# A change to a kernel

A Trainium2 kernel in raw Bass. Each change is traced through the code before it is run; then its result is given, and at the end why.

## The inputs

From the reference program:

~~~python
D_MODEL = 1024
BATCH = 1
SEQ = 1024
DEPTH = 1
DEC_BATCH = 8
DEC_SEQ = 1
PAST_LEN = 8192
PAGE_SIZE = 128
MLA_HEADS = 8
MLA_NOPE = 64
MLA_ROPE = 32
MLA_VDIM = 64
Q_LORA = 384
KV_LORA = 256
HG_HEADS = 4
HG_DK = 128
HG_DV = 128
HG_CHUNK = 32
MLA_WIDTH = MLA_HEADS * MLA_VDIM
HG_QK = HG_HEADS * HG_DK
HG_WIDTH = HG_HEADS * HG_DV
MIX_WIDTH = MLA_WIDTH + HG_WIDTH
OFF_CKV = Q_LORA
OFF_KR = OFF_CKV + KV_LORA
OFF_HG = OFF_KR + MLA_ROPE
IN_COLS = OFF_HG + 2 * HG_QK + 2 * HG_WIDTH
MEM_TOKENS = 256
MEM_HEADS = 4
MEM_HDIM = 128
D_FF = 2816
CONV_W = 3
Q_BLOCK = 128
ROPE_BASE = 10000.0
EPS = 1e-6
kernel_name = 'hybrid_mla_hgrn2_decode_step'
~~~

The reference program's inputs, by name, type and shape:

~~~text
x_prompt: float32 [1, 1024, 1024]
x_sample: float32 [8, 1, 1024]
mem_prompt: float32 [1, 256, 1024]
cache_ckv: float32 [1, 640, 128, 256]
cache_krope: float32 [1, 640, 128, 32]
page_table: int32 [8, 64]
cache_mem_k: float32 [1, 8, 256, 4, 128]
cache_mem_v: float32 [1, 8, 256, 4, 128]
state_hgrn: float32 [1, 8, 4, 128, 128]
state_conv: float32 [1, 8, 2, 2816]
norm_mix: float32 [1, 1024]
w_in: float32 [1, 1024, 2720]
norm_q: float32 [1, 384]
norm_kv: float32 [1, 256]
w_uq: float32 [1, 384, 8, 96]
w_uk: float32 [1, 256, 8, 64]
w_uv: float32 [1, 256, 8, 64]
hg_lb_raw: float32 [2, 512]
norm_hg: float32 [1, 128]
w_out: float32 [1, 1024, 1024]
norm_memx: float32 [1, 1024]
norm_mem: float32 [1, 1024]
w_mq: float32 [1, 1024, 4, 128]
w_mk: float32 [1, 1024, 4, 128]
w_mv: float32 [1, 1024, 4, 128]
w_mo: float32 [1, 4, 128, 1024]
norm_ffn: float32 [1, 1024]
w_up: float32 [1, 1024, 5632]
conv_w: float32 [1, 3, 2816]
conv_b: float32 [1, 2816]
w_down: float32 [1, 2816, 1024]
norm_final: float32 [1024]
~~~

## The kernel

This version passes the check below. Parts that the changes do not touch are left out, as marked.

~~~python
from contextlib import ExitStack
import numpy as np
import concourse.bass as bass
from concourse import mybir
ALU = mybir.AluOpType
ACT = mybir.ActivationFunctionType
AX = mybir.AxisListType.X
F32 = mybir.dt.float32
F32R = mybir.dt.float32r
I32 = mybir.dt.int32
U32 = mybir.dt.uint32
P = 128
# ... lines 13 to 15 left out
NT = T // P
# ... lines 17 to 22 left out
H = 8
# ... lines 24 to 54 left out
def build_program(nc, i, o):
    ctx = ExitStack()
    with ctx:
# ... lines 58 to 132 left out
        QK4, = place(A0, A1, ("QK4", [P, H // 2, 4, TT], F32))
# ... lines 134 to 138 left out
        ckl1 = at("ckl1", [P, TT], F32R, A0 + (2 * H - 1) * TT * 4)
# ... lines 140 to 146 left out
        rc1, rk1, KRT0, KPT0, KPT1, qlatR, qlat, qr = place(
            XT0, W0, *page(1), ("KRT0", [P, 512], F32), *[(f"KPT{n}", [P, 1024], F32) for n in (0, 1)],
            ("qlatR", [P, 2 * KV * 2, NS, H], F32), ("qlat", [P, KV, NS, H], F32), ("qr", [P, NS, H], F32))
# ... lines 150 to 158 left out
        wukT = at("wukT", [P, H, KVL], F32, XT0 + (GP * (KVL + ROPE) + 512) * 4)
# ... lines 160 to 164 left out
        nMx, snew, wnew, expd = dsm[0:NS, 104:136], dsm[0:NS, 136:144], dsm[0:NS, 168:200], dsm[0:NS, 200:328]
# ... lines 166 to 236 left out
        trig_in, wuv_in, ckv_out, kr_out = sem("trig_in"), sem("wuv_in"), sem("ckv_out"), sem("kr_out")
# ... lines 238 to 241 left out
        def use(key, banks, by):
            before = [last_of[b] for b in banks if b in last_of]
            stream = "r" if by[0] == "r" else "d"
            nth[stream] += 1
            nth[by] += 1
            uses[key] = (nth[stream], banks, by, nth[by], before, stream)
            for b in banks:
                last_of[b] = (by, nth[by])
# ... lines 250 to 260 left out
        def emptied(eng, key):
            eng.wait_ge(freed[uses[key][2]], uses[key][3])
# ... lines 263 to 267 left out
        def scores_of(n):
            q, b = units[n][0], uses[("S", n)][1][0]
# ... lines 270 to 292 left out
        for p2 in range(H // 2):
            job(("un", p2), KQ, [(64 * n, cols(w_uq, h * QK, h * QK + NOPE)) for n, h in enumerate((2 * p2, 2 * p2 + 1))])
# ... lines 295 to 298 left out
        for p2 in range(H // 2):
            job(("uk", p2), KV, [(0, cols(w_uk, p2 * P, p2 * P + P))])
# ... lines 301 to 321 left out
            f0, f1 = FPARTS[n][0], FPARTS[n][-1] + 1
            job(("down", n, c), f1 - f0, [(0, cols(w_down[f0 * P:f1 * P], c * P, c * P + P))])
        for kind, what in ffn_order():
            if kind == "up":
                for m, name in enumerate(("a", "b")):
                    job((name, what), KD, [(0, cols(w_up, m * FF + what * P, m * FF + what * P + P))])
                    if what in (NF - 3, NF - 2):
                        down_job(last, 2 * (what - NF + 3) + m)
            elif what[0] < last or what[1] >= 4:
                down_job(*what)
        def in_last(name):
            return name[0] == "down" and name[1] == last
        ring_jobs = [j for j in range(len(jobs)) if not in_last(jobs[j][0])]
        ring_place = {j: n for n, j in enumerate(ring_jobs)}
        def wtile(ring, at_, k):
            return ring[at_ % 2][:, 0:k * P].rearrange("p (k m) -> p k m", k=k)
        def weights(j):
            name, k = jobs[j][0], jobs[j][1]
            if in_last(name):
                c = name[2]
                if c < 4:
                    return lasth[c][:, :, :], lastl[c][:, :, :]
                home, part = (ring_place[job_no[("a", NF - 1)]] + (c - 4) // 2) % 2, slice(512 * (c % 2), 512 * (c % 2) + 512)
                return tuple(ring[home][:, part].rearrange("p (k m) -> p k m", k=4) for ring in (whi, wlo))
            return wtile(whi, ring_place[j], k), wtile(wlo, ring_place[j], k)
        hi_before, ss_before, a_, b_ = {}, {}, 0, 0
        for name, n in (("mix", KD), ("q", KQ), ("memx", KD), ("mem", KD), ("ffn", KD), ("final", KD)):
            hi_before[name], ss_before[name] = a_, b_
            a_, b_ = a_ + n, b_ + (1 if name == "mix" else n - 1)
        X_ACT = (0, 2, 4, 6, 7, 8)
        for n in range(NT + 1):
            if n == 4:
                use("cst", [2], "v")
            for half in range(2):
                use(("x", n, half), [(2 * n + half) % 8], "s" if half == 0 and n in X_ACT else "v")
        use("scv", [2], "v")
        use("idx", [0], "v")
        rec_bank = [0]
        def use_rec(key, by):
            rec_bank[0] ^= 1
            use(key, [6 + rec_bank[0]], by)
        def plan_recurrence(h):
            use_rec(("tk", h, 0), "rs"), use_rec(("tk", h, 1), "rs")
            use_rec(("a", h, 0), "rv")
            use_rec(("tv", h, 0), "rs"), use_rec(("tv", h, 1), "rs")
            use_rec(("a", h, 1), "rv")
            for half in range(2):
                for c in range(4):
                    use_rec(("u", h, half, c), "rs")
            use_rec(("ts", h), "rv")
            use_rec(("o", h, 0), "rv")
            use_rec(("ot", h, 0), "rv")
            use_rec(("sk", h, 0), "rv"), use_rec(("sk", h, 1), "rv")
            use_rec(("so", h, 0), "rv"), use_rec(("so", h, 1), "rv")
            use_rec(("o", h, 1), "rv")
            use_rec(("ot", h, 1), "rv")
            use_rec(("sot", h), "rv")
        for h in range(HG):
            for name in ("f", "g", "q", "i"):
                use_dense((name, h))
                if (name, h) == ("f", 0):
                    use_stat("stat_mix")
            plan_recurrence(h)
        for name in (("cq", 0), ("cq", 1), ("cq", 2), ("ckv", 0)):
            use_dense(name)
        use_stat("stat_q")
        use_dense(("ckv", 1))
        use_dense("kr")
        use_dense(("un", 0), "s")
        use("stat_kv", [6, 7], "s")
        use_dense(("un", 1), "s")
        use(("stat_kv", "samples"), [6], "s")
        for p2 in range(2, H // 2):
            use_dense(("un", p2), "s")
        for g in range(2):
            use_dense(("ur", g)), use_dense(("us", g))
        for p2 in range(H // 2):
            use_dense(("uk", p2), "s")
        rows_out = [("ckvo", 0), ("ckvo", 2), ("ckvo", 4), ("ckvo", 6), "kro", "ckvs", "krs"]
        for n in range(NT):
# ... lines 402 to 411 stand in the diff
        value_bank = {n: 6 + k % 2 for k, n in enumerate(value_units)}
        def value_unit(n):
            return n if n in value_bank else n + 1
        def turn_bank(n, half):
            return 4 + (n % 2 if units[n][0] < 2 else half)
        def plan_s(n):
            use(("S", n), [2 * (n % 2)] if units[n][0] < 2 else [2 * (n % 2), 2 * (n % 2) + 1], "es")
        plan_s(0), plan_s(1)
        for n, (q, heads) in enumerate(units):
            if n + 2 < len(units):
                plan_s(n + 2)
            for half in range(1 if q < 2 else 2):
                use(("pt", n, half), [turn_bank(n, half)], "sv"[half])
            if n - 1 in value_bank:
# ... lines 426 to 440 stand in the diff
        def turned(n):
            return PTr[buffer_of(n)]
        def plan_parts(g):
            use(("pp", g, 0), [0, 1], "s")
            use(("pp", g, 1), [2, 3], "s")
        plan_parts(0)
        use(("ps", 0), [4], "s")
        for g in range(GT):
            use(("gpt", g), [7], "s")
            if g + 1 < GT:
                plan_parts(g + 1)
            else:
                use("m1", [4], "v")
                use("m2", [0], "v")
            use(("go", g), [6], "s")
            if g + 1 < GT:
                use(("ps", g + 1), [4 + (g + 1) % 2], "s")
        use("fin", [6, 7], "v")
        use("lt", [6], "v")
        use("oT", [7], "v")
        for c in range(KD):
            use_dense(("out", c))
        for h in range(MH):
            if h in (1, 2):
                for half in range(2):
                    use(("mx", h - 1, half), [6 + half], "sv"[half])
            use_dense(("mq", h))
            if h == 0:
                use_stat("stat_memx")
        use("stat_mem", [6], "s")
        for n, name in enumerate(("mk", "mv")):
            for h in range(MH):
                use((name, h), [(4 * n + h) % 6], "v")
        for m in range(2):
            use(("mko", m), [6 + m], "s")
        for m in range(2):
            use(("mvt", m), [m], "s")
        use("qs", [2], "v")
        munits = [(q, hp) for q in range(NT) for hp in range(MH // 2)]
        def plan_ms(n):
            use(("ms", n), [n % 2], "ms")
        plan_ms(0), plan_ms(1)
        for n in range(len(munits)):
            if n + 2 < len(munits):
                plan_ms(n + 2)
            use(("mpt", n), [2 + n % 2], "s")
            if n:
                use(("mpo", n - 1), [4 + (n - 1) % 2], "v")
            if n == 12:
                use("sct", [6], "s")
            elif n == 13:
                use("spt", [7], "v")
            elif n == 14:
                use("spv", [6, 7], "v")
        use(("mpo", len(munits) - 1), [4 + (len(munits) - 1) % 2], "v")
        use("spo", [0], "v")
        sample_at = {4 + b: b for b in range(NS)}
        for c in range(KD):
            use_dense(("mo", c))
        for kind, what in ffn_order():
            if kind == "up":
                use_dense(("a", what))
                if what == 0:
                    use_stat("stat_ffn")
                use_dense(("b", what))
            elif what[0] < last:
                use_dense(("down", *what))
        end_banks, end_uses = [*uses[("a", NF - 1)][1], 6, 7, *uses[("b", NF - 1)][1]], [0]
        def use_end(key, by):
            use(key, [end_banks[end_uses[0] % 8]], by)
            end_uses[0] += 1
        def plan_y(n):
            use_end(("y", n, 0), "s"), use_end(("y", n, 1), "v")
        for c in range(KD):
            use_end(("end", 0, c), "v")
        for f in range(0, NF, 4):
            use_end(("tail", f), "s")
        for cc in (1, 2):
            for c in range(KD):
                use_end(("end", cc, c), "v")
# ... lines 521 to 562 left out
        def _(sp):
# ... lines 564 to 574 left out
            for j in range(2, len(jobs)):
                load_weight(sp, j)
                if j == job_no[("out", 1)]:
                    sp.dma_start(wuv[:, :, :], cols(w_uv, 0, H * VD)).then_inc(wuv_in, 16)
# ... lines 579 to 590 left out
                if j == job_no[("uk", H // 2 - 1)]:
                    sp.wait_ge(rstd_new, 3)
                    sp.dma_start(wuk[:, :, :], cols(w_uk, 0, H * NOPE)).then_inc(wuk_in, 16)
# ... lines 594 to 616 left out
                if j == job_no[("us", 1)]:
                    sp.wait_ge(rstd_new, 3)
                    sp.dma_start(wuv[:, :, :], cols(w_uv, 0, H * VD)).then_inc(wuv_in, 16)
# ... lines 620 to 627 left out
            for sm, n in ((sb_out, HG), (hst_out, HG), (ckv_out, 2), (kr_out, 2), (mk_out, 1), (mv_out, 1), (tail_out, 2), (cs_out, 1)):
# ... lines 629 to 639 left out
        def _(gp):
# ... lines 641 to 659 left out
            def load_pages(g):
                if g == 0:
                    emptied(gp, "idx")
                    gp.wait_ge(xt_out, 16)
                    gp.wait_ge(w_split, job_no[("uk", H // 2 - 1)] + 1)
                    full(gp, ("uk", H // 2 - 1))
                elif 2 <= g < SLOTS - 1:
                    full(gp, ("S", pair_end[g - 2]))
                elif g == SLOTS - 1:
                    full(gp, ("po", len(units) - 1))
# ... lines 670 to 695 left out
        def _(pe):
# ... lines 697 to 835 left out
                elif slot == 14:
                    hg_out(h, 0)
                elif slot == 19:
                    hg_turn_out(h, 0)
                elif slot == 20:
                    hg_sample_update(h)
                elif slot == 23:
                    hg_sample_out(h)
                elif slot == 26:
                    hg_out(h, 1)
                elif slot == 30:
                    hg_turn_out(h, 1)
                elif slot == 31:
                    hg_sample_turn_out(h)
            for h in range(HG):
                for n, name in enumerate(("f", "g", "q", "i")):
                    dense((name, h), XH, XL, mix_ready, then=lambda t: recurrence(h - 1, 8 * n + t) if h
                          else sample_sums("mix") if (name, t) == ("g", 0) else None)
                    if (name, h) == ("f", 0):
                        prompt_sums("mix")
            for n, name in enumerate((("cq", 0), ("cq", 1), ("cq", 2), ("ckv", 0))):
                dense(name, XH, XL, mix_ready, then=lambda t: recurrence(HG - 1, 8 * n + t))
            dense(("ckv", 1), XH, XL, mix_ready, then=lambda t: prompt_sums("q") if t == 2 else sample_sums("q") if t == 4 else None)
            dense("kr", XH, XL, mix_ready)
            def q_ready(t):
                pe.wait_ge(lo_done, hi_before["q"] + t + 1)
            for p2 in range(H // 2):
                dense(("un", p2), cqh, cql, q_ready, then=lambda t: prompt_sums("kv") if (p2, t) == (1, 0) else sample_sums("kv") if (p2, t) == (2, 0) else None)
            for g in range(2):
                dense(("ur", g), cqh, cql, q_ready)
                dense(("us", g), cqh, cql, q_ready)
            for p2 in range(H // 2):
                dense(("uk", p2), ckh, ckl, lambda t: pe.wait_ge(kv_lo, t + 1))
            pe.wait_ge(wuv_in, 16)
            for n in range(NT):
                key = ("v", n)
                begin(key)
                for c in range(KV):
                    ins = pe.matmul(bank(key), ckvT[:, c, n * P:n * P + P], wuv[:, c, :], start=(c == 0), stop=(c == KV - 1))
                end(ins)
                if n < 4:
                    turn(("ckvo", 2 * n), [ckvT[:, c, m * P:m * P + P] for m in (2 * n, 2 * n + 1) for c in range(KV)])
                elif n == 4:
                    begin("kro")
                    for m in range(NT):
                        ins = pe.transpose(bank("kro")[:, m * ROPE:m * ROPE + ROPE], trig[96:P, m * P:m * P + P], ident[96:P, 96:P])
                    end(ins)
                elif n == 5:
                    turn("ckvs", [ckvT[:, c, T:TT] for c in range(KV)])
                elif n == 6:
                    begin("krs")
                    end(pe.transpose(bank("krs")[0:NS, 0:ROPE], trig[96:P, T:TT], ident[96:P, 96:P]))
            def attention_scores(n):
                q, heads = units[n]
                key = ("S", n)
                begin(key)
                w = (q + 1) * P
                for hh, h in enumerate(heads):
                    for c0 in range(0, w, 512):
                        c1 = min(w, c0 + 512)
                        if len(heads) == 1:
                            out = bank(key, c0 // 512)[:, 0:c1 - c0]
                        else:
                            out = scores_of(n)[:, hh, 0:w]
                        ins = pe.matmul(out, q_of(h)[0:QK, q * P:q * P + P], k_of(h)[0:QK, c0:c1], start=True, stop=True)
                end(ins)
            def turn_probabilities(n):
                q, heads = units[n]
                pe.wait_ge(p_new, n + 1)
                if len(heads) == 1:
                    for half in range(2):
                        turn(("pt", n, half), [Pr[n % 2][:, m * P:m * P + P] for m in range(4 * half, min(q + 1, 4 * half + 4))])
                else:
                    tiles = [[Pr[n % 2][:, 512 * hh + m * P:512 * hh + m * P + P] for m in range(q + 1)] for hh in range(2)]
                    if q < 2:
                        turn(("pt", n, 0), tiles[0] + tiles[1])
                    else:
                        for hh in range(2):
                            turn(("pt", n, hh), tiles[hh])
            def pair_values(n):
# ... lines 916 to 923 stand in the diff
                    for hh, h in enumerate(heads):
                        r = 64 * hh
                        ins = pe.matmul(PS[r:r + 64, uses[key][1][0], 0:P], V[:, m, h * VD:h * VD + VD], turned(n)[:, 4 * hh + m, :],
                                        start=(m == 0), stop=(m == q), skip_group_check=True)
                end(ins)
            def attention_values(n):
                q, (h,) = units[n]
                key = ("po", n)
                begin(key)
                for m in range(q + 1):
                    for hh in range(2):
                        if m % 4 == 0:
                            emptied(pe, ("pt", n + hh - 1, m // 4))
                        r, c = 64 * hh, (h - 1 + hh) * VD
                        ins = pe.matmul(PS[r:r + 64, uses[key][1][0], 0:P], V[:, m, c:c + VD], turned(n + hh - 1)[:, m, :],
# ... lines 939 to 944 stand in the diff
                    attention_values(n)
            def latent_queries(n):
                if n == 2:
                    pe.wait_ge(wuk_in, 16)
                    pe.wait_ge(xt_out, 16)
                if 2 <= n < 4:
                    for m in (2 * n - 4, 2 * n - 3):
                        turn(("wk", m), [wuk[:, c, (2 * m + hh) * NOPE:(2 * m + hh + 1) * NOPE] for hh in range(2) for c in range(KV)])
                elif n == 4:
                    begin("qlat")
                    for m in range(4):
                        emptied(pe, ("wk", m))
                    for c in range(KV):
                        for h in range(H):
                            ins = pe.matmul(bank("qlat")[:, c * 64 + h * NS:c * 64 + h * NS + NS], wukT[0:NOPE, h, c * P:c * P + P],
                                            small[0:NOPE, 24 + h * NS:24 + h * NS + NS], start=True, stop=True)
                    end(ins)
                elif n == 5:
                    begin("snew")
                    emptied(pe, "qlat")
                    for c in range(KV):
                        pe.matmul(bank("snew")[0:NS, 0:64], small[:, 8 * c:8 * c + 8], qlat[:, c, :, :].rearrange("p b h -> p (b h)"),
                                  start=(c == 0), stop=False, skip_group_check=True)
                    end(pe.matmul(bank("snew")[0:NS, 0:64], krs0, qr[0:ROPE, :, :], start=False, stop=True, skip_group_check=True))
                    turn("ckvn", [small[:, 8 * c:8 * c + 8] for c in range(KV)])
            emptied(pe, ("uk", H // 2 - 1))
            pe.wait_ge(krk_new, 1)
            pe.wait_ge(q_new, 2)
            attention_scores(0)
            attention_scores(1)
            for n in range(len(units)):
                if n + 2 < len(units):
                    attention_scores(n + 2)
                turn_probabilities(n)
                if n - 1 in value_bank:
                    unit_values(n - 1)
                latent_queries(n)
            unit_values(len(units) - 1)
            def part_scores(g):
                begin(("pp", g, 0)), begin(("pp", g, 1))
                b, kr = g // NG, KRT[g % 2][:, :]
                pe.wait_ge(kr_turned, g + 1)
                for r in range(4):
                    q4 = slice(32 * r, 32 * r + 32)
                    pe.matmul(PS[0:H, r, :], qr[q4, b, :], kr[q4, :], start=True, stop=False, skip_group_check=True,
                              tile_position=(32 * r, 0))
                def slice_of(s):
                    n, l = (s - 1) // 2, (s - 1) % 2
                    return qlatR[:, 2 * n + l, b, :], KPT[(4 * g + n) % KSLOTS][:, l * 512:l * 512 + 512]
                for s in range(1, 8):
                    q, kp = slice_of(s)
                    j = 32 * (s % 4)
                    if s % 2:
                        pe.wait_ge(kp_turned, 5 * g + (s + 1) // 2)
                    for r in range(4):
                        q4 = slice(32 * r, 32 * r + 32)
                        ins = pe.matmul(PS[j:j + H, r, :], q[q4, :], kp[q4, :], start=(s < 4), stop=(s in (6, 7)), skip_group_check=True,
                                        tile_position=(32 * r, j))
                if g:
                    turn_weights(g - 1)
                pe.wait_ge(kp_turned, 5 * g + 5)
                q, kp = slice_of(8)
                for r in range(4):
                    q4 = slice(32 * r, 32 * r + 32)
                    for c in range(2):
                        ins = pe.matmul(PS[32 * c:32 * c + H, r, 256 * c:256 * c + 256], q[q4, :], kp[q4, 256 * c:256 * c + 256],
                                        start=False, stop=True, skip_group_check=True, tile_position=(32 * r, 32 * c))
                    if r % 2:
                        end(ins)
            def sum_scores(g):
                key = ("ps", g)
                begin(key)
                for half in range(2):
                    emptied(pe, ("pp", g, half))
                    for j in range(4):
                        ins = pe.matmul(PS[32 * j:32 * j + 32, uses[key][1][0], 256 * half:256 * half + 256].rearrange("p (r c) -> p r c", r=2), sel32[:, :],
                                        pieces[:, 2 * half:2 * half + 2, j * P:j * P + P], start=(half == 0), stop=(half == 1), skip_group_check=True)
                end(ins)
            def turn_weights(g):
                emptied(pe, ("ps", g))
# ... lines 1025 to 1084 left out
            for p2 in range(H // 2):
                for c in range(KV):
                    ins = pe.matmul(bank("oT")[:, p2 * 16:p2 * 16 + 16], wuv[:, c, p2 * P:p2 * P + P], lat[:, c, :, 2 * p2:2 * p2 + 2],
# ... lines 1088 to 1234 left out
        def _(act):
# ... lines 1236 to 1410 left out
            def nope_out(p2):
                key = ("un", p2)
                full(act, key)
                act.activation(by3(q_of(2 * p2)[0:NOPE, :]), chunks(key, 0, 64), ACT.Copy, scale=SCALE)
                act.activation(by3(q_of(2 * p2 + 1)[0:NOPE, :]), chunks(key, 64, P), ACT.Copy, scale=SCALE).then_inc(freed["s"], 1)
# ... lines 1416 to 1419 left out
            def keys_out(p2):
                key = ("uk", p2)
                full(act, key)
                act.activation(by3(k_of(2 * p2)[0:NOPE, :]), chunks(key, 0, 64), ACT.Copy)
                act.activation(by3(k_of(2 * p2 + 1)[0:NOPE, :]), chunks(key, 64, P), ACT.Copy).then_inc(freed["s"], 1)
            nope_out(0)
            rstd_columns("kv", RB2[:, :], KVL, lambda: nope_out(1))
            for p2 in range(2, H // 2):
                nope_out(p2)
# ... lines 1429 to 1436 left out
            rope_keys(range(4, H)).then_inc(krk_new, 1)
# ... lines 1438 to 1442 left out
            act.dma_start(o["krope_prompt"][0, 0].rearrange("(n p) r -> p n r", p=P), kro[:, 0:NT, :]).then_inc(kr_out, 16)
            act.dma_start(o["krope_sample"][0, :, 0], kro[0:NS, NT, :]).then_inc(kr_out, 16)
            emptied(act, "ckvs")
            act.dma_start(o["ckv_prompt"][0, 0].rearrange("(n p) l -> p n l", p=P), ckvo[:, :, :]).then_inc(ckv_out, 16)
            act.dma_start(o["ckv_sample"][0, :, 0], ckvos[:, :]).then_inc(ckv_out, 16)
            def exp_scores(n):
                q, heads = units[n]
                w = (q + 1) * P
                act.wait_ge(p_max, n + 1)
                if n >= 2:
                    full(act, ("pt", n - 2, 0 if units[n - 2][0] < 2 else 1))
# ... lines 1454 to 1467 left out
            def values_out(n):
                q, heads = units[n]
# ... lines 1470 to 1474 left out
            for n, (q, heads) in enumerate(units):
                key = ("pt", n, 0)
                m = min(q + 1, 4)
                if n == 1:
                    act.wait_ge(kr_out, 32)
                    act.wait_ge(ckv_out, 32)
# ... lines 1481 to 1488 left out
                if n + 2 < len(units):
# ... lines 1490 to 1492 left out
                if n in (2, 3):
                    act.wait_ge(xt_out, 16)
                    m = 2 * n - 4
                    copy_out(("wk", m), wukT[0:NOPE, 2 * m:2 * m + 2, :].rearrange("p h l -> p (h l)"), bank(("wk", m))[0:NOPE, :])
            values_out(len(units) - 1)
# ... lines 1498 to 1519 left out
            for g in range(GT):
# ... lines 1521 to 1528 left out
                else:
                    cat_high(0), cat_high(1)
                    act.wait_ge(c_new, 1)
                    act.activation(wnew[:, 0:H], wnew[:, 0:H], ACT.Exp).then_inc(c_exp, 1)
# ... lines 1533 to 1653 left out
        def _(ve):
# ... lines 1655 to 1923 left out
            for k in range(KQ):
                ve.tensor_tensor(cqr[:, k, :], cqr[:, k, :], RB2[:, :], ALU.mult).then_inc(cq_new, 1)
            scaled(("ckv", 1), ckvT[:, 1, :], RB1[:, :])
            ve.wait_ge(cq_new, KQ)
            for k in range(KQ):
                ve.wait_ge(hi_done, base + k + 1)
                ve.scalar_tensor_tensor(out=cql[:, k, :], in0=cqr[:, k, :], scalar=gains[:, 40 + k:41 + k], in1=cqh[:, k, :],
                                        op0=ALU.mult, op1=ALU.subtract).then_inc(lo_done, 1)
            ve.wait_ge(kv_sq, 2)
            ve.tensor_tensor(SS[:, :], SS[:, :], SQ[:, :], ALU.add).then_inc(kv_sum, 1)
            full(ve, "kr")
            ve.wait_ge(trig_in, 16)
            ve.tensor_tensor(by3(trig[96:P, :]), chunks("kr", 64, 96), by3(trig[0:32, :]), ALU.mult)
            ve.wait_ge(lo_done, hi_before["q"] + KQ)
            take_now(ve.tensor_tensor(by3(cqr[96:P, 2, :]), chunks("kr", 96, P), by3(trig[32:64, :]), ALU.mult))
            step(ve.tensor_tensor(trig[96:P, :], trig[96:P, :], cqr[96:P, 2, :], ALU.add))
            ve.tensor_tensor(trig[96:P, :], trig[96:P, :], RB1[96:P, :], ALU.mult).then_inc(krT_new, 1)
            refine("stat_kv", RB2)
            for c in range(KV):
                ve.scalar_tensor_tensor(out=ckvT[:, c, :], in0=ckvT[:, c, :], scalar=gains[:, 43 + c:44 + c], in1=RB2[:, :],
                                        op0=ALU.mult, op1=ALU.mult).then_inc(kv_new, 1)
            for c in range(KV):
                ve.wait_ge(kv_hi, c + 1)
                ve.tensor_tensor(ckl[c][:, :], ckvT[:, c, :], ckh[:, c, :], ALU.subtract).then_inc(kv_lo, 1)
            ve.wait_ge(trig4_in, 8 * 16)
            ve.wait_ge(krT_new, 1)
            for g in range(2):
                for name, trigs, out in (("ur", cos4, ropeA), ("us", sin4, ropeB)):
                    full(ve, (name, g))
                    take_now(ve.scalar_tensor_tensor(out=by3(out[:, :]), in0=chunks((name, g)), scalar=SCALE, in1=by3(trigs[:, :]),
                                                     op0=ALU.mult, op1=ALU.mult))
                for n in range(4):
                    r = slice(32 * n, 32 * n + 32)
                    ins = ve.tensor_tensor(q_of(4 * g + n)[64:96, :], ropeA[r, :], ropeB[r, :], ALU.add)
                ins.then_inc(q_new, 1)
                ve.wait_ge(q_new, g + 1)
            emptied(ve, ("un", H // 2 - 1))
            ve.tensor_copy(small[:, 0:16].rearrange("p (c b) -> p c b", c=KV), ckvT[:, :, T:TT])
            ve.tensor_copy(small[96:P, 16:24], trig[96:P, T:TT])
            step(ve.tensor_copy(small[0:QK, 24:88].rearrange("p (a c b) -> p a c b", a=H // 2, c=2), QK4[0:QK, :, 0:2, T:TT]))
            for n in range(NT):
                full(ve, ("v", n))
                take(ve.tensor_copy(V[:, n, :], bank(("v", n))))
                if n < 4:
                    key = ("ckvo", 2 * n)
                    full(ve, key)
                    take(ve.tensor_copy(ckvo[:, 2 * n:2 * n + 2, :].rearrange("p n l -> p (n l)"), bank(key)))
                elif n == 5:
                    full(ve, "ckvs")
                    take(ve.tensor_copy(ckvos[:, :], bank("ckvs")[0:NS, 0:KVL]))
            def softmax_max(n):
                q, heads = units[n]
                w = (q + 1) * P
                key = ("S", n)
                full(ve, key)
                if len(heads) == 1:
                    b0 = uses[key][1][0]
                    diagonal = PS[:, b0 + q // 4, (q % 4) * P:(q % 4 + 1) * P]
                    step(ve.tensor_tensor(diagonal, diagonal, causal[:, :], ALU.add))
                    ve.tensor_reduce(small[:, 96 + 2 * (n % 4):97 + 2 * (n % 4)], PS[:, b0:b0 + 2, :].rearrange("p b k -> p (b k)")[:, 0:w], AX, ALU.max,
                                     negate=True).then_inc(p_max, 1)
                else:
                    diagonal, c = scores_of(n)[:, :, q * P:w], 96 + 2 * (n % 4)
                    step(ve.tensor_tensor(diagonal, diagonal, bc(causal[:, :], 1, 2), ALU.add))
                    ve.tensor_reduce(small[:, c:c + 2], scores_of(n), AX, ALU.max, negate=True).then_inc(p_max, 1)
            def softmax_scale(n):
                q, heads = units[n]
                w = (q + 1) * P
                emptied(ve, ("S", n))
                c = 2 * (n % 4)
                if len(heads) == 1:
                    step(ve.reciprocal(small[:, 112 + c:113 + c], small[:, 104 + c:105 + c]))
                    ins = ve.tensor_scalar(Pr[n % 2][:, 0:w], Pr[n % 2][:, 0:w], small[:, 112 + c:113 + c], None, ALU.mult)
                else:
                    step(ve.reciprocal(small[:, 112 + c:114 + c], small[:, 104 + c:106 + c]))
                    for hh in range(2):
                        row = Pr[n % 2][:, 512 * hh:512 * hh + w]
                        ins = ve.tensor_scalar(row, row, small[:, 112 + c + hh:113 + c + hh], None, ALU.mult)
                ins.then_inc(p_new, 1)
            softmax_max(0)
            softmax_max(1)
            softmax_scale(0)
            for n, (q, heads) in enumerate(units):
                if n + 2 < len(units):
                    softmax_max(n + 2)
                if n + 1 < len(units):
                    softmax_scale(n + 1)
                if q >= 2:
                    key = ("pt", n, 1)
                    full(ve, key)
                    if values_before(n) is not None:
                        full(ve, ("po", values_before(n)))
                    m = q + 1 if len(heads) == 2 else q - 3
                    take(ve.tensor_copy(turned(n)[:, 4:4 + m, :].rearrange("p m q -> p (m q)"), bank(key)[:, 0:m * P]))
                if n in (2, 3):
                    m = 2 * n - 3
                    full(ve, ("wk", m))
                    take(ve.tensor_copy(wukT[0:NOPE, 2 * m:2 * m + 2, :].rearrange("p h l -> p (h l)"), bank(("wk", m))[0:NOPE, :]))
                if n == 3:
                    ve.wait_ge(ckv_out, 32)
                    for r in range(4):
                        ve.tensor_copy(qr[32 * r:32 * r + 32, :, :], small[64:96, 24:88].rearrange("p (h b) -> p b h", h=H))
                    ve.tensor_copy(krs0, small[96:P, 16:24])
                elif n == 4:
                    full(ve, "qlat")
                    take_now(ve.tensor_copy(qlat[:, :, :, :], bank("qlat")[:, 0:P].rearrange("p (c h b) -> p c b h", c=KV, h=H)))
                elif 6 <= n < 10:
                    r = n - 6
                    for a in range(4):
                        ve.tensor_copy(qlatR[32 * r:32 * r + 32, a::4, :, :], qlat[32 * a:32 * a + 32, :, :, :])
                elif n == 5:
                    full(ve, "snew")
                    take_now(ve.tensor_tensor(sprod, bank("snew")[0:NS, 0:64].rearrange("p (b h) -> p b h", b=NS), bc(ident[0:NS, 0:NS], 2, H), ALU.mult))
                    step(ve.tensor_reduce(snew, sprod.rearrange("p b h -> p h b"), AX, ALU.add))
                    full(ve, "ckvn")
                    take(ve.tensor_copy(ckvN[:, 0:KVL], bank("ckvn")[0:NS, 0:KVL]))
                    ve.memset(ckvN[:, KVL:KVL + 1], 1.0)
                    ve.memset(wnew, 0.0)
            def turn_rope_keys(g):
                ve.wait_ge(page_in[g % SLOTS], 32 * (g // SLOTS + 1))
                if g >= 2:
                    full(ve, ("pp", g - 2, 1))
                ve.transpose(KRT[g % 2][:, :], rk[g % SLOTS][:, :, :].rearrange("p t r -> p (t r)")).then_inc(kr_turned, 1)
            def turn_key_pair(g, n):
                before = 4 * g + n - KSLOTS
                if before >= 0:
                    full(ve, ("pp", before // 4, 1))
                if n == 3:
                    turn_last_slice(g, 0)
                    return
                ve.transpose(KPT[(4 * g + n) % KSLOTS][:, :].rearrange("p (l t c) -> p l t c", l=2, t=GP),
                             rc[g % SLOTS][:, :, 64 * n:64 * n + 64].rearrange("p t (l c) -> p l t c", l=2)).then_inc(kp_turned, 1)
            def turn_last_slice(g, l):
                ve.transpose(KPT[(4 * g + 3) % KSLOTS][:, 512 * l:512 * l + 512].rearrange("p (t c) -> p t c", t=GP),
                             rc[g % SLOTS][:, :, 192 + 32 * l:224 + 32 * l]).then_inc(kp_turned, 1)
            def group_max(g):
                full(ve, ("ps", g))
                ve.tensor_reduce(nmax[:, g:g + 1], bank(("ps", g)), AX, ALU.max, negate=True).then_inc(g_max, 1)
                if g % NG == NG - 1:
                    b = g // NG
                    ve.wait_ge(g_max, g + 1)
                    ve.tensor_reduce(nmS[:, b:b + 1], nmax[:, NG * b:NG * b + NG], AX, ALU.min).then_inc(seq_w, 1)
            def sequence_total(b):
                ve.wait_ge(seq_wd, b + 1)
                step(ve.tensor_tensor(lprod, lsum[:, NG * b:NG * b + NG], wgt, ALU.mult))
                ve.tensor_reduce(Oacc[:, b, KVL:KVL + 1], lprod, AX, ALU.add).then_inc(seq_l, 1)
            emptied(ve, ("S", len(units) - 1))
            ve.memset(PS[:, 0:4, :], 0.0).then_inc(part_zero, 1)
            turn_rope_keys(0)
            for n in range(3):
                turn_key_pair(0, n)
            full(ve, ("po", len(units) - 1))
            ve.tensor_reduce(sel32[:, :], ident[:, :].rearrange("p (j h) -> p h j", j=4), AX, ALU.add)
            turn_key_pair(0, 3)
            turn_last_slice(0, 1)
            step(ve.memset(Oacc[:, NS - 1, 0:KVL], 0.0))
            for g in range(GT):
                if g + 1 < GT:
                    turn_rope_keys(g + 1)
                    for n in range(4):
                        turn_key_pair(g + 1, n)
                group_max(g)
                if g + 1 < GT:
                    turn_last_slice(g + 1, 1)
            full(ve, "m1")
            step(ve.tensor_reduce(nMx, bank("m1")[0:NS, 0:P].rearrange("p (j h) -> p h j", j=4), AX, ALU.min))
            take_now(ve.scalar_tensor_tensor(out=nMx[:, 0:H], in0=snew, scalar=-1.0, in1=nMx[:, 0:H], op0=ALU.mult, op1=ALU.min))
            ve.tensor_copy(expd.rearrange("p (j h) -> p j h", j=4), bc(nMx, 1, 4)).then_inc(c_diff, 1)
            ve.tensor_tensor(wnew[:, 0:H], snew, nMx[:, 0:H], ALU.add).then_inc(c_new, 1)
# ... lines 2093 to 2118 left out
            for c in range(KV):
                ins = ve.tensor_copy(lat[:, c, :, :].rearrange("p (k j) h -> p k j h", k=2),
                                     bank("lt").rearrange("p (k c j h) -> p c k j h", k=2, c=KV, j=4)[:, c, :, :, 0:H])
# ... lines 2122 to 2309 left out
~~~

## The check

Each version is built for the chip and then run in the instruction-level simulator with its race detector on. The run must end, and the outputs must be finite and agree with the reference within bounds. A version can fail by a data race, a semaphore race, a deadlock, NaN or inf, wrong values, a read of memory that it has not written, or a refusal by the build. The simulator fills memory that was never written with NaN and refuses most reads of bytes that still belong to an earlier tile.

## Change 1, to the kernel above

~~~diff
--- before.py
+++ after.py
@@ -402,10 +402,9 @@
             use(("v", n), [6 if n % 2 == 0 else 3 * (dense_set[0] ^ 1)], "v")
             if n < len(rows_out):
                 use(rows_out[n], [7], "s" if rows_out[n] in ("kro", "krs") else "v")
-        units = [(q, (2 * p2, 2 * p2 + 1)) for q in range(2) for p2 in range(H // 2)]
-        FIRST, pair_end = len(units), []
+        units, pair_end = [], []
         for p2 in range(H // 2):
-            for q in (4, 2, 5, 3, 6, 7):
+            for q in (4, 0, 5, 1, 6, 2, 7, 3):
                 units += [(q, (2 * p2, 2 * p2 + 1))] if q < 4 else [(q, (2 * p2,)), (q, (2 * p2 + 1,))]
             pair_end.append(len(units) - 1)
         value_units = [n for n, (q, heads) in enumerate(units) if heads[-1] % 2]
@@ -426,15 +425,15 @@
                 use(("po", n - 1), [value_bank[n - 1]], "s")
             if 2 <= n < 4:
                 for m in (2 * n - 4, 2 * n - 3):
-                    use(("wk", m), [1 + 2 * (m % 2)], "sv"[m % 2])
+                    use(("wk", m), [7 - m % 2], "sv"[m % 2])
             elif n == 4:
-                use("qlat", [1], "v")
+                use("qlat", [6], "v")
             elif n == 5:
-                use("snew", [3], "v")
-                use("ckvn", [1], "v")
+                use("snew", [7], "v")
+                use("ckvn", [6], "v")
         use(("po", len(units) - 1), [value_bank[len(units) - 1]], "s")
         def buffer_of(n):
-            return n % 2 if n < FIRST else n % 4
+            return n % 2 if n < 4 else n % 4
         def values_before(n):
             before = [m for m in range(n) if buffer_of(m) == buffer_of(n)]
             return value_unit(before[-1]) if before else None
@@ -916,8 +915,6 @@
                 q, heads = units[n]
                 key = ("po", n)
                 begin(key)
-                if n == 0:
-                    emptied(pe, ("v", NT - 1))
                 for hh in range(1 if q < 2 else 2):
                     emptied(pe, ("pt", n, hh))
                 for m in range(q + 1):
@@ -939,6 +936,8 @@
                                         start=(m == 0), stop=(m == q), skip_group_check=True)
                 end(ins)
             def unit_values(n):
+                if n == value_units[0]:
+                    emptied(pe, ("v", NT - 1))
                 if len(units[n][1]) == 2:
                     pair_values(n)
                 else:
~~~

### Trace

1. The diff, in order.
 - Hunk 1 rebuilds `units`. There are now twelve entries per head pair, in the q order 4, 0, 5, 1, 6, 2, 7, 3. `pair_end` and `value_units` change with it, and `FIRST` goes.
 - Hunk 2 moves `wk` to banks 7 and 6, `qlat` to 6, `snew` to 7 and `ckvn` to 6. `buffer_of` uses two buffers only while `n < 4`.
 - Hunk 3 removes the wait on `("v", NT - 1)` from `pair_values`.
 - Hunk 4 puts that wait in `unit_values`, at `value_units[0]`.

2. The unit list.
 - Units 0 and 1 are q=4 with heads 0 and 1. Unit 2 is q=0 with pair (0,1). Units 3 and 4 are q=5 and unit 5 is q=1. Units 6 and 7 are q=6, unit 8 is q=2, units 9 and 10 are q=7, and unit 11 is q=3.
 - The pattern repeats with period 12, for 48 units. The old count was 8 + 4·10 = 48.
 - `pair_end` is 11, 23, 35, 47.
 - `value_units` is 1, 2, 4, 5, 7, 8, 10, 11, 13 and so on. Banks alternate: po(1) in 6, po(2) in 7, po(4) in 6, po(5) in 7.

3. Is V complete before its first use? The first value call is `unit_values(1)`, made at n=2, and 1 is `value_units[0]`. `emptied(pe, ("v", NT - 1))` therefore stands before the first `attention_values`. Later calls follow on the same queue, so the moved wait is sound.

4. Do pages overwrite q or k too early? Page group g waits on `full(gp, ("S", pair_end[g - 2]))`. Group 2 now waits on S(11), and every score of pair 0 is in units 0 to 11. Matmuls complete in program order, so all pair-0 reads are finished. For the last pair 47 is the final unit.

5. Score banks.
 - S(0) takes [0,1], S(1) takes [2,3], S(2) takes [0], S(3) takes [2,3], S(4) takes [0,1].
 - The old `wk` banks 1 and 3 would now collide with these, which the bank move avoids.
 - `use` collects the last user of each bank, so S(4) collects S(2) on bank 0 and S(0) on bank 1. The body of `begin` is left out.

6. Banks 6 and 7 and their waiting order.
 - At n=2, po(1) is in 6, wk0 in 7 and wk1 in 6.
 - At n=3, po(2) in 7 follows wk0, wk2 in 7 follows po(2), and wk3 in 6 follows wk1.
 - At n=4, qlat in 6 follows wk3. At n=5, po(4) in 6 follows qlat, snew in 7 follows wk2, and ckvn in 6 follows po(4). At n=6, po(5) in 7 follows snew.
 - PE issues in that order: `turn_probabilities`, `unit_values`, then `latent_queries`.

7. Can these waits form a cycle?
 - At n=2, PE's wk1 needs po(1) emptied by ScalarE. ScalarE's exp(4) needs `p_max` 5, hence S(4), which PE issued at the top of n=2.
 - At n=3, VectorE's max(5) follows only its own wk1 copy, and PE has already turned wk1.
 - po(4) needs VectorE's qlat copy at n=4, which needs po(2) from PE's n=3.
 - The order of `values_out` on ScalarE is left out, but no cycle appears in what is printed.

8. `PTr` slots.
 - Units 0 to 11 get buffers 0, 1, 0, 1, 0, 1, 2, 3, 0, 1, 2, 3.
 - Single-head pairs (0,1), (3,4), (6,7), (9,10) and (15,16) use distinct buffers: 0/1, 1/0, 2/3, 1/2, 3/0.
 - `values_before` gives unit 2 po(1), unit 3 po(1), unit 4 po(2), unit 5 po(4), unit 8 po(4), unit 9 po(5), unit 10 po(7) and unit 16 po(13). Each is the last reader of its buffer, and PE can issue it without the later copy.

9. Who now writes `PTr[1]` first?
 - On ScalarE, unit 1 is preceded by `if n == 1:` with `act.wait_ge(kr_out, 32)` and `act.wait_ge(ckv_out, 32)`. These hold until the DMAs have finished reading `kro`, `ckvo` and `ckvos`. They stand just before the turned-probability copy, where `key` and `m` have just been set, so they appear to guard the first write into `turned(1)`.
 - Unit 0 has no such wait, so `PTr[0]` is not the buffer guarded.
 - Formerly unit 1 had q=0 and one half, which belonged to ScalarE. VectorE's first `turned` copy came at unit 8, long after its own `ve.wait_ge(ckv_out, 32)` at n=3.

10. The same place after the change.
 - Unit 1 has q=4, so `if q >= 2:` holds for VectorE at n=1. It runs `ve.tensor_copy(turned(n)[:, 4:4+m, :]...)` with m = q − 3 = 1, so slot 4 of `PTr[1]` is written.
 - Its waits are `full(ve, ("pt", 1, 1))` and nothing more, because `values_before(1)` is None.

11. Does something order it indirectly?
 - pt(1,1) follows PE's turn, which needs `p_new` 2, exp(1) and the emptying of bank 5 after pt(0,1). pt(1,0) needs pt(0,0) emptied by ScalarE at n=0. None of these lies behind ScalarE's n=1 waits.
 - VectorE's `ckv_out` wait is two trips later, and it never waits on `kr_out`.
 - ScalarE issued the output DMAs earlier, but issue is not completion. The Trainium skill's DMA page makes the full completion count the sign that a transfer has landed.
 - VectorE can therefore write while the DMA still reads.

12. Is the overlap certain? The placement of `PTr`, `ckvo` and `kro` is left out. The waits could instead guard the destination of `values_out`, since po(0) was formerly emptied in that trip. Their position ahead of the copy, and their start at the second buffer, favour `PTr[1]`.

13. Remaining places. `exp_scores` picks half 0 or 1 by the q of n−2, which suits mixed orders. `Pr[n % 2]` and the statistics at `n % 4` are unaffected. `PTr[2]` is first written at unit 6, after wuk's last read at n=3. The operands keep their engines and shapes.

14. Weighing. Bank order, value readiness, page reuse and slot reuse all close. What stays open is VectorE's half-1 copy of unit 1 into `PTr[1]`, which escapes the guard that ScalarE keeps for that unit. The likely first failure is an unordered write against the output DMA's read. The hidden placement leaves a fair chance of passing.

Verdict before the run: it fails with a data race (chance of passing: 37 in 100).

### Result

The version failed with a data race.

~~~text
RaceCondition: Single-core race (core 0)
WRITE(PT1_122) without proper synchronization with prior op READ(ckvos_124) that updates ckv_out to 32, but this WRITE only waited on ckv_out >= 0. The prior op is SDMA packets on HWDGE queue of Activation (qActDynamicHW) engines 0,1,2,3,4,5,6,7 (#25 on engine 0).
Prior Instruction I-16909 : ACT DMACopy out=[dt.float32@out_ckv_sample_dram_set:[[256, 8], [1, 256]]] in=[dt.float32@ckvos_124_set:[[256, 8], [1, 256]]] queue=qActDynamicHW mode=Copy oob_is_err=True cce_op=AluOpType.bypass single_packet=False ant_dge_precooked=True  update:S[ckv_out]+=16
Current Instruction I-19341 : DVE TensorCopy wait:S[dense_full]>=84 out=[dt.float32@PT1_122_set+512:[[1024, 128], [1, 128]]] in=[dt.float32@PS_set+2560:[[4096, 128], [1, 128]]]  update:S[freed_v]++1
~~~

## Trying a fix

Steps 9 to 11 of the trace found this fault: I-19341 is VectorE's half-1 copy of unit 1 into `PT1` slot 4 (offset 512), waiting on `ckv_out` >= 0, and I-16909 reads `ckvos`. VectorE needs ScalarE's guard before that copy, both counts of 32.

~~~diff
--- before.py
+++ after.py
@@ -2009,4 +2009,7 @@
                     softmax_scale(n + 1)
                 if q >= 2:
+                    if n == 1:
+                        ve.wait_ge(kr_out, 32)
+                        ve.wait_ge(ckv_out, 32)
                     key = ("pt", n, 1)
                     full(ve, key)
~~~

Both output transfers now finish before VectorE first writes `PTr[1]`, and its later copies follow in the same queue. ScalarE issues all four DMAs before its unit loop, and VectorE has already emptied `ckvs`, so no cycle arises. Unit 0's copies came earlier without a report. A second fault may hide in left-out placements, such as an earlier first write of `PTr[2]` or `PTr[3]`. Chance of passing: 80 in 100.

The patched version passed the check.

The pass confirms that ordering VectorE's first write of `PTr[1]` after the output transfers closes the race; the patched version was not run on a chip. This cures the fault and keeps the whole change; VectorE now waits for those transfers at n=1, before its copy. "both counts of 32" claims more than the message shows: only `ckv_out` is named, and the `kr_out` wait was not tested alone. VectorE's `ckv_out` wait at n=3 is now redundant.

## Why change 1 failed

The deciding rule, from the Trainium skill's DMA page, is that only the full completion count shows a transfer has finished. A wait for that count orders the queue that makes it, and another queue only where that one waits on something done after it; VectorE's copy had neither. In the passing kernel ScalarE alone copied unit 1, behind its own wait, and VectorE's first such copy followed its n=3 wait. A chip can be harmed too: a late DMA could send probabilities out as `ckv_sample`; how often is not run.

The trace in hindsight. Steps 9 to 11 decided it, and the run bears them out.

Step 7 is false in "VectorE's max(5) follows only its own wk1 copy": `softmax_max(5)` also runs `full(ve, key)` on S(5), and `softmax_scale(3)` with its `emptied(ve, ("S", n))` precedes it on that queue. The conclusion drawn, that no cycle appears, does not suffer. Step 13's "The operands keep their engines and shapes" is too wide: by step 10 VectorE now writes part of `PTr[1]` for unit 1, where formerly ScalarE alone did.

Steps 9 and 12 inferred the overlap with the output buffers from the place of the waits, as placement is left out; the message confirms `PT1` against `ckvos`, while `ckvo` and `kro` stay unconfirmed. Step 7 also rested on the left-out `values_out` order. The pass of the patched version leaves no simulator failure from the new order.

To carry over. When a reordered work list moves a buffer's first write to another engine, check that before that write this engine waits for the completion of DMAs still reading the bytes, either itself or through an increment that another engine makes after such a wait; a wait on the former writer's queue alone does not order it.
